# Tensor engine's last trip of the attention loop: the second pair of gate projections moved relative to the sample work

A Trainium2 kernel in raw Bass, reviewed for correctness before it was run.

## The reference

~~~python
import math
import jax
import jax.numpy as jnp
from jax import lax
import numpy as np
D_MODEL = 1024
BATCH = 1
SEQ = 256
DEPTH = 2
DEC_BATCH = 8
DEC_SEQ = 1
PAST_LEN = 2048
PAGE_SIZE = 128
RWKV_HEADS = 8
RWKV_HEAD_DIM = 64
RWKV_WIDTH = RWKV_HEADS * RWKV_HEAD_DIM
DECAY_LORA = 64
ICLR_LORA = 64
GATE_LORA = 128
GN_EPS = 64e-5
MLA_HEADS = 8
QK_NOPE_DIM = 64
QK_ROPE_DIM = 32
V_HEAD_DIM = 64
MLA_WIDTH = MLA_HEADS * V_HEAD_DIM
Q_LORA = 256
KV_LORA = 128
ROPE_THETA = 10000.0
MLA_SCALE = (QK_NOPE_DIM + QK_ROPE_DIM) ** -0.5
Q_BLOCK = 128
RWKV_PROJ = 3 * RWKV_WIDTH + DECAY_LORA + ICLR_LORA + GATE_LORA
MLA_PROJ = Q_LORA + KV_LORA + QK_ROPE_DIM
IN_PROJ = RWKV_PROJ + MLA_PROJ
MIX_WIDTH = RWKV_WIDTH + MLA_WIDTH
N_MEM = 256
MEM_HEADS = 4
MEM_HEAD_DIM = D_MODEL // MEM_HEADS
D_FF = 2816
RMS_EPS = 1e-6
kernel_name = 'hymba_rwkv7_mla_macaron_step'
def rmsnorm(x, g):
    xf = x.astype(jnp.float32)
    y = xf * lax.rsqrt(jnp.mean(xf * xf, axis=-1, keepdims=True) + RMS_EPS)
    return (y * g.astype(jnp.float32)).astype(x.dtype)
def swiglu_ffn(h, w_gate, w_up, w_down):
    return (jax.nn.silu(h @ w_gate) * (h @ w_up)) @ w_down
def rope(x, pos):
    half = QK_ROPE_DIM // 2
    inv_freq = ROPE_THETA ** (-jnp.arange(half, dtype=jnp.float32) / half)
    ang = pos.astype(jnp.float32)[:, None] * inv_freq[None, :]
    ang = ang.reshape((ang.shape[0],) + (1,) * (x.ndim - 3) + (half,))
    cos, sin = jnp.cos(ang), jnp.sin(ang)
    xf = x.astype(jnp.float32)
    x1, x2 = xf[..., :half], xf[..., half:]
    return jnp.concatenate([x1 * cos - x2 * sin, x1 * sin + x2 * cos], axis=-1).astype(x.dtype)
def token_shift(p, prev, mu):
    p_prev = jnp.concatenate([prev[:, None, :].astype(p.dtype), p[:, :-1]], axis=1)
    return p + (p_prev - p) * mu, p[:, -1]
def rwkv7_mix(p, s0, w0, w_up, a0, a_up, g_up, k_k, k_a, r_k, gn_w, gn_b):
    B, T, _ = p.shape
    H, N, W = RWKV_HEADS, RWKV_HEAD_DIM, RWKV_WIDTH
    o1 = 3 * W
    r = p[..., :W]
    k = p[..., W:2 * W]
    v = p[..., 2 * W:o1]
    wd = p[..., o1:o1 + DECAY_LORA]
    ad = p[..., o1 + DECAY_LORA:o1 + DECAY_LORA + ICLR_LORA]
    gd = p[..., o1 + DECAY_LORA + ICLR_LORA:]
    w_log = -jax.nn.softplus(-(w0 + jnp.tanh(wd) @ w_up)) - 0.5
    decay = jnp.exp(-jnp.exp(w_log.astype(jnp.float32)))
    a = jax.nn.sigmoid(a0 + ad @ a_up)
    g = jax.nn.sigmoid(gd) @ g_up
    heads = lambda t: t.astype(jnp.float32).reshape(B, T, H, N)
    kk = heads(k * k_k)
    kk = kk / jnp.maximum(jnp.linalg.norm(kk, axis=-1, keepdims=True), 1e-12)
    k = k * (1.0 + (a - 1.0) * k_a)
    r_h, k_h, v_h, a_h, w_h = heads(r), heads(k), heads(v), heads(a), heads(decay)
    b_h = kk * a_h
    def step(S, inp):
        r_t, w_t, k_t, v_t, kk_t, b_t = inp
        S_kk = jnp.einsum('bhvk,bhk->bhv', S, kk_t)
        S = S * w_t[:, :, None, :] - S_kk[..., None] * b_t[:, :, None, :] + v_t[..., None] * k_t[:, :, None, :]
        return S, jnp.einsum('bhvk,bhk->bhv', S, r_t)
    seq_first = lambda t: jnp.swapaxes(t, 0, 1)
    xs = (seq_first(r_h), seq_first(w_h), seq_first(k_h), seq_first(v_h), seq_first(kk), seq_first(b_h))
    s_last, o = lax.scan(step, s0.astype(jnp.float32), xs)
    o = seq_first(o)
    mean = jnp.mean(o, axis=-1, keepdims=True)
    var = jnp.mean(jnp.square(o - mean), axis=-1, keepdims=True)
    o = ((o - mean) * lax.rsqrt(var + GN_EPS)).reshape(B, T, W) * gn_w + gn_b
    bonus = jnp.sum(r_h * k_h * r_k, axis=-1, keepdims=True) * v_h
    out = (o + bonus.reshape(B, T, W)) * g
    return out.astype(p.dtype), s_last.astype(s0.dtype)
def mla_project(pm, pos, q_norm, w_uq, kv_norm, w_uk):
    B, T, _ = pm.shape
    c_q = rmsnorm(pm[..., :Q_LORA], q_norm)
    c_kv = rmsnorm(pm[..., Q_LORA:Q_LORA + KV_LORA], kv_norm)
    k_rope = rope(pm[..., Q_LORA + KV_LORA:], pos)
    q = (c_q @ w_uq).reshape(B, T, MLA_HEADS, QK_NOPE_DIM + QK_ROPE_DIM)
    q_rope = rope(q[..., QK_NOPE_DIM:], pos)
    q_lat = jnp.einsum('bthd,chd->bthc', q[..., :QK_NOPE_DIM], w_uk)
    return q_lat, q_rope, c_kv, k_rope
def mla_scores(q_lat, q_rope, c_kv, k_rope):
    s = jnp.einsum('bqhc,bkc->bhqk', q_lat, c_kv) + jnp.einsum('bqhr,bkr->bhqk', q_rope, k_rope)
    return s.astype(jnp.float32) * MLA_SCALE
def mla_attend_prompt(q_lat, q_rope, c_kv, k_rope):
    B, T, H, C = q_lat.shape
    nb = T // Q_BLOCK
    blocks = lambda t: jnp.moveaxis(t.reshape((B, nb, Q_BLOCK) + t.shape[2:]), 1, 0)
    k_pos = jnp.arange(T)
    def one_block(args):
        i, ql, qr = args
        s = mla_scores(ql, qr, c_kv, k_rope)
        q_pos = i * Q_BLOCK + jnp.arange(Q_BLOCK)
        s = jnp.where(k_pos[None, :] <= q_pos[:, None], s, -jnp.inf)
        pr = jax.nn.softmax(s, axis=-1).astype(c_kv.dtype)
        return jnp.einsum('bhqk,bkc->bqhc', pr, c_kv)
    o = lax.map(one_block, (jnp.arange(nb), blocks(q_lat), blocks(q_rope)))
    return jnp.moveaxis(o, 0, 1).reshape(B, T, H, C)
def mla_attend_sample(q_lat, q_rope, c_new, kr_new, ckv_past, kr_past):
    T = q_lat.shape[1]
    P = ckv_past.shape[1]
    s_past = mla_scores(q_lat, q_rope, ckv_past, kr_past)
    causal = jnp.tril(jnp.ones((T, T), dtype=bool))
    s_new = jnp.where(causal, mla_scores(q_lat, q_rope, c_new, kr_new), -jnp.inf)
    pr = jax.nn.softmax(jnp.concatenate([s_past, s_new], axis=-1), axis=-1).astype(c_new.dtype)
    return (jnp.einsum('bhqk,bkc->bqhc', pr[..., :P], ckv_past)
            + jnp.einsum('bhqk,bkc->bqhc', pr[..., P:], c_new))
def memory_kv(mem, g, w_k, w_v):
    m = rmsnorm(mem, g)
    shp = (mem.shape[0], mem.shape[1], MEM_HEADS, MEM_HEAD_DIM)
    return (m @ w_k).reshape(shp), (m @ w_v).reshape(shp)
def memory_cross_attend(h, mem_k, mem_v, w_q, w_o):
    B, T, _ = h.shape
    q = (h @ w_q).reshape(B, T, MEM_HEADS, MEM_HEAD_DIM)
    s = jnp.einsum('bthd,bmhd->bhtm', q, mem_k).astype(jnp.float32) * (MEM_HEAD_DIM ** -0.5)
    pr = jax.nn.softmax(s, axis=-1).astype(mem_v.dtype)
    return jnp.einsum('bhtm,bmhd->bthd', pr, mem_v).reshape(B, T, D_MODEL) @ w_o
def setup_inputs(seed: int = 0) -> dict:
    key = jax.random.key(seed)
    ks = iter(jax.random.split(key, 64))
    def nrm(shape, scale=1.0):
        return jax.random.normal(next(ks), shape, jnp.float32) * scale
    def gain(shape):
        return 1.0 + nrm(shape, 0.02)
    L, D = DEPTH, D_MODEL
    n_pages = PAST_LEN // PAGE_SIZE
    n_phys = (DEC_BATCH * n_pages * 5) // 4
    page_table = jax.random.permutation(next(ks), n_phys)[:DEC_BATCH * n_pages]
    page_table = page_table.reshape(DEC_BATCH, n_pages).astype(jnp.int32)
    return {
        'x_prompt': nrm((BATCH, SEQ, D)),
        'x_sample': nrm((DEC_BATCH, DEC_SEQ, D)),
        'cache_ckv': nrm((L, n_phys, PAGE_SIZE, KV_LORA)),
        'cache_krope': nrm((L, n_phys, PAGE_SIZE, QK_ROPE_DIM)),
        'state_wkv': nrm((L, DEC_BATCH, RWKV_HEADS, RWKV_HEAD_DIM, RWKV_HEAD_DIM), 0.3),
        'state_shift': nrm((L, DEC_BATCH, RWKV_PROJ)),
        'cache_mem_k': nrm((L, DEC_BATCH, N_MEM, MEM_HEADS, MEM_HEAD_DIM)),
        'cache_mem_v': nrm((L, DEC_BATCH, N_MEM, MEM_HEADS, MEM_HEAD_DIM)),
        'page_table': page_table,
        'mem_prompt': nrm((BATCH, N_MEM, D)),
        'norm_ffn1': gain((L, D)),
        'ffn1_w_gate': nrm((L, D, D_FF), D ** -0.5),
        'ffn1_w_up': nrm((L, D, D_FF), D ** -0.5),
        'ffn1_w_down': nrm((L, D_FF, D), D_FF ** -0.5),
        'norm_mix': gain((L, D)),
        'w_in': nrm((L, D, IN_PROJ), D ** -0.5),
        'shift_mu': jax.random.uniform(next(ks), (L, RWKV_PROJ), jnp.float32, 0.1, 0.9),
        'rwkv_w0': nrm((L, RWKV_WIDTH), 0.5),
        'rwkv_w_up': nrm((L, DECAY_LORA, RWKV_WIDTH), 0.5 * DECAY_LORA ** -0.5),
        'rwkv_a0': nrm((L, RWKV_WIDTH), 0.5),
        'rwkv_a_up': nrm((L, ICLR_LORA, RWKV_WIDTH), 0.5 * ICLR_LORA ** -0.5),
        'rwkv_g_up': nrm((L, GATE_LORA, RWKV_WIDTH), 2.0 * GATE_LORA ** -0.5),
        'rwkv_k_k': 0.85 + nrm((L, RWKV_WIDTH), 0.05),
        'rwkv_k_a': 1.0 + nrm((L, RWKV_WIDTH), 0.05),
        'rwkv_r_k': nrm((L, RWKV_HEADS, RWKV_HEAD_DIM), 0.1),
        'rwkv_gn_w': gain((L, RWKV_WIDTH)),
        'rwkv_gn_b': nrm((L, RWKV_WIDTH), 0.02),
        'mla_q_norm': gain((L, Q_LORA)),
        'mla_w_uq': nrm((L, Q_LORA, MLA_HEADS * (QK_NOPE_DIM + QK_ROPE_DIM)), Q_LORA ** -0.5),
        'mla_kv_norm': gain((L, KV_LORA)),
        'mla_w_uk': nrm((L, KV_LORA, MLA_HEADS, QK_NOPE_DIM), KV_LORA ** -0.5),
        'mla_w_uv': nrm((L, KV_LORA, MLA_HEADS, V_HEAD_DIM), KV_LORA ** -0.5),
        'w_out': nrm((L, MIX_WIDTH, D), MIX_WIDTH ** -0.5),
        'norm_cross': gain((L, D)),
        'norm_mem': gain((L, D)),
        'mem_w_q': nrm((L, D, D), D ** -0.5),
        'mem_w_k': nrm((L, D, D), D ** -0.5),
        'mem_w_v': nrm((L, D, D), D ** -0.5),
        'mem_w_o': nrm((L, D, D), D ** -0.5),
        'norm_ffn2': gain((L, D)),
        'ffn2_w_gate': nrm((L, D, D_FF), D ** -0.5),
        'ffn2_w_up': nrm((L, D, D_FF), D ** -0.5),
        'ffn2_w_down': nrm((L, D_FF, D), D_FF ** -0.5),
        'norm_final': gain((D,)),
    }
def reference(x_prompt, x_sample, cache_ckv, cache_krope, state_wkv, state_shift, cache_mem_k, cache_mem_v,
              page_table, mem_prompt,
              norm_ffn1, ffn1_w_gate, ffn1_w_up, ffn1_w_down, norm_mix, w_in, shift_mu,
              rwkv_w0, rwkv_w_up, rwkv_a0, rwkv_a_up, rwkv_g_up, rwkv_k_k, rwkv_k_a, rwkv_r_k, rwkv_gn_w, rwkv_gn_b,
              mla_q_norm, mla_w_uq, mla_kv_norm, mla_w_uk, mla_w_uv, w_out,
              norm_cross, norm_mem, mem_w_q, mem_w_k, mem_w_v, mem_w_o,
              norm_ffn2, ffn2_w_gate, ffn2_w_up, ffn2_w_down, norm_final):
    def trunk(x, pos, shift0, wkv0, mem_k, mem_v, attend):
        B, T, _ = x.shape
        ckvs, krs, wkvs, shifts = [], [], [], []
        for l in range(DEPTH):
            h = rmsnorm(x, norm_ffn1[l])
            x = x + 0.5 * swiglu_ffn(h, ffn1_w_gate[l], ffn1_w_up[l], ffn1_w_down[l])
            h = rmsnorm(x, norm_mix[l])
            proj = h @ w_in[l]
            p_rwkv, shift_last = token_shift(proj[..., :RWKV_PROJ], shift0[l], shift_mu[l])
            o_rwkv, wkv_last = rwkv7_mix(p_rwkv, wkv0[l], rwkv_w0[l], rwkv_w_up[l], rwkv_a0[l], rwkv_a_up[l],
                                         rwkv_g_up[l], rwkv_k_k[l], rwkv_k_a[l], rwkv_r_k[l],
                                         rwkv_gn_w[l], rwkv_gn_b[l])
            q_lat, q_rope, c_kv, k_rope = mla_project(proj[..., RWKV_PROJ:], pos, mla_q_norm[l], mla_w_uq[l],
                                                      mla_kv_norm[l], mla_w_uk[l])
            o_lat = attend(l, q_lat, q_rope, c_kv, k_rope)
            o_mla = jnp.einsum('bthc,chd->bthd', o_lat, mla_w_uv[l]).reshape(B, T, MLA_WIDTH)
            x = x + jnp.concatenate([o_rwkv, o_mla], axis=-1) @ w_out[l]
            h = rmsnorm(x, norm_cross[l])
            x = x + memory_cross_attend(h, mem_k[l], mem_v[l], mem_w_q[l], mem_w_o[l])
            h = rmsnorm(x, norm_ffn2[l])
            x = x + 0.5 * swiglu_ffn(h, ffn2_w_gate[l], ffn2_w_up[l], ffn2_w_down[l])
            ckvs.append(c_kv)
            krs.append(k_rope)
            wkvs.append(wkv_last)
            shifts.append(shift_last)
        return rmsnorm(x, norm_final), jnp.stack(ckvs), jnp.stack(krs), jnp.stack(wkvs), jnp.stack(shifts)
    Bp, Tp, _ = x_prompt.shape
    mem_k_list, mem_v_list = [], []
    for l in range(DEPTH):
        mk, mv = memory_kv(mem_prompt, norm_mem[l], mem_w_k[l], mem_w_v[l])
        mem_k_list.append(mk)
        mem_v_list.append(mv)
    new_mem_k_prompt = jnp.stack(mem_k_list)
    new_mem_v_prompt = jnp.stack(mem_v_list)
    y_prompt, new_ckv_prompt, new_krope_prompt, new_wkv_prompt, new_shift_prompt = trunk(
        x_prompt, jnp.arange(Tp),
        jnp.zeros((DEPTH, Bp, RWKV_PROJ), x_prompt.dtype),
        jnp.zeros((DEPTH, Bp, RWKV_HEADS, RWKV_HEAD_DIM, RWKV_HEAD_DIM), state_wkv.dtype),
        new_mem_k_prompt, new_mem_v_prompt,
        lambda l, ql, qr, c, k: mla_attend_prompt(ql, qr, c, k))
    Bd, Td, _ = x_sample.shape
    past_len = page_table.shape[1] * PAGE_SIZE
    def attend_sample(l, ql, qr, c, k):
        ckv_past = cache_ckv[l, page_table].reshape(Bd, past_len, KV_LORA)
        kr_past = cache_krope[l, page_table].reshape(Bd, past_len, QK_ROPE_DIM)
        return mla_attend_sample(ql, qr, c, k, ckv_past, kr_past)
    y_sample, new_ckv_sample, new_krope_sample, new_wkv_sample, new_shift_sample = trunk(
        x_sample, past_len + jnp.arange(Td), state_shift, state_wkv, cache_mem_k, cache_mem_v, attend_sample)
    return (y_prompt, y_sample, new_ckv_prompt, new_krope_prompt, new_wkv_prompt, new_shift_prompt,
            new_mem_k_prompt, new_mem_v_prompt, new_ckv_sample, new_krope_sample, new_wkv_sample, new_shift_sample)
_drawn_inputs = setup_inputs
def setup_inputs(seed=0):
    import zlib
    import numpy as np
    out = dict(_drawn_inputs(seed))
    spreads = {}
    factors = {'cache_krope': 3.705,
     'norm_ffn1': 3.015,
     'rwkv_k_k': 3.164,
     'rwkv_gn_w': 2.78,
     'rwkv_gn_b': 2.702,
     'mla_q_norm': 8.0,
     'mla_kv_norm': 3.182,
     'norm_cross': 8.0,
     'norm_mem': 2.871,
     'norm_ffn2': 5.306,
     'norm_final': 2.772}
    for name, (base, spread) in spreads.items():
        noise = np.random.default_rng([zlib.crc32(name.encode()), seed]).standard_normal(out[name].shape)
        drawn = base * np.exp(spread * noise) if base else spread * noise
        out[name] = jnp.asarray(drawn.astype(out[name].dtype))
    for name, factor in factors.items():
        out[name] = (out[name] * factor).astype(out[name].dtype)
    return out
~~~

## The kernel before

This version passed the check below.

Parts that the change does not touch are left out, as marked.

~~~python
from contextlib import ExitStack
import numpy as np
import concourse.bass as bass
from concourse import mybir
ALU = mybir.AluOpType
ACT = mybir.ActivationFunctionType
AX = mybir.AxisListType
F32 = mybir.dt.float32
I32 = mybir.dt.int32
P = 128
DEPTH, D, SEQ, NS = 2, 1024, 256, 8
NT = SEQ + NS
KD = D // P
FF = 2816
KF = FF // P
H, HD = 8, 64
NJ = H // 2
RW = 14
NOPE, ROPE, CL = 64, 32, 128
QT = 2
PAST, PAGE = 2048, 128
JS = PAST // P
REC = 2 * CL + ROPE
SLOTS = 4
CHUNK = 64
LEVELS = 6
MH, MD, NM = 4, 256, 256
MLA_SCALE = (NOPE + ROPE) ** -0.5
MEM_SCALE = MD ** -0.5
RMS_EPS, GN_EPS = 1e-6, 64e-5
DECAY_C = float(np.exp(-0.5))
NEG = -1e30
VEC = {}
# ... lines 34 to 37 left out
NV = sum(t for _, t in VEC.values())
CON = {}
# ... lines 40 to 43 left out
NC_ = sum(t for _, t in CON.values())
SW = {}
# ... lines 46 to 48 left out
NSW = sum(t for _, t in SW.values())
C_IN, C_OUT, C_Q, C_MEMK, C_MEMV, C_O = 0, 9, 13, 17, 21, 25
C_BLOCKS = 29
C_SLOTS = 2
C_EARLY = C_OUT + 2
SP_PAGES = 16
RECORDS = 4
LAG = 0
NEAR = 12
FIRST = 1
SCALED = ACT.Copy
GATE_BANKS = (1, 7, 5, 6)
MIXED = [12, 13, 4, 5, 6, 7, 0, 1, 2, 3, 8, 9, 10, 11]
EARLY = 3 * CHUNK
UNITS = [(0, 0, 4), (0, 4, 4)] + [(1, h, 2) for h in range(0, H, 2)]
# ... lines 64 to 90 left out
MILESTONES = {
# ... lines 92 to 98 left out
MILESTONE_OF = {name: shared for shared, names in MILESTONES.items() for name in names.split()}
# ... lines 100 to 120 left out
def build(nc, t, totals):
# ... lines 122 to 124 left out
    def signal(name):
# ... lines 126 to 129 left out
        if name not in signals:
            unit = 16 if "loaded" in name or "spread" in name or "stored" in name else 1
            signals[name] = Signal(name, ctx.enter_context(nc.semaphore(name)), totals.get(name, (0, 0)), where, unit)
        return signals[name]
    def sbuf(name, shape, dtype=F32):
        return ctx.enter_context(nc.sbuf_tensor(name, shape, dtype))
    with ctx:
        ctx.enter_context(nc.allow_non_contiguous_dma("small strided pieces"))
        bank = [ctx.enter_context(nc.psum_tensor(f"bank{i}", [P, 512], F32)) for i in range(8)]
# ... lines 139 to 154 left out
        ARENA = 25140
        arena = sbuf("arena", [P, ARENA])
        vec_dram = nc.dram_tensor("sample_vectors", (6, NS, H * HD), F32, kind="Internal").ap()
        out_dram = nc.dram_tensor("sample_outputs", (NS, H * HD), F32, kind="Internal").ap()
# ... lines 159 to 176 left out
        MIX = r.at
# ... lines 178 to 198 left out
        RECORDS_AT = r.at
# ... lines 200 to 224 left out
        AR = r.take(NJ, 2, SEQ)
# ... lines 226 to 229 left out
        MB = [r.take(2, NJ, 2, CHUNK) for _ in range(2)]
        MK = [r.take(2, NJ, 2, CHUNK) for _ in range(2)]
        Ml = [r.take(H, CHUNK) for _ in range(2)]
        X = [r.take(H, CHUNK) for _ in range(2)]
        XT = [r.take(H, CHUNK) for _ in range(2)]
        Y = [dinv.rearrange("p j t -> p (j t)")[:, 512 * T:512 * T + 512] for T in range(2)]
        U = [Kt.rearrange("p j t -> p (j t)")[:, 512 * T:512 * T + 512] for T in range(2)]
        G = [dex.rearrange("p j t -> p (j t)")[:, 512 * T:512 * T + 512] for T in range(2)]
        squared = p[:, 8:12, :].rearrange("p j t -> p (j t)")
        Zd = G[0]
        WT = [Ml[n // 2].rearrange("p m t -> p (m t)")[:, 256 * (n % 2):256 * (n % 2) + 256] for n in range(4)]
        Z = [None] + [a.rearrange("p m t -> p (m t)") for a in X]
# ... lines 242 to 250 left out
        S = r.take(32, HD)
# ... lines 252 to 280 left out
        KT = r.take(KD, NM)
        V = r.take(2, D)
# ... lines 283 to 296 left out
        SCORE_BANKS = (4, 5, 0, 1)
# ... lines 298 to 483 left out
        def _(pe):
# ... lines 485 to 535 left out
                _, slot, k = place(n)
                pe.wait_ge(*signal(f"block_loaded{slot}").at(k))
                return ring_c[:, slot, :]
            def project(first, tile, n, rhs, ready, width=NT, h=None):
                blk = first + tile // 2
                if tile % 2 == 0:
                    block_of(blk)
                w = ring_c[:, place(blk)[1], :].rearrange("p (u k n) -> p u k n", u=2, k=KD)
                for k in range(KD):
                    if h is not None and tile == 0:
                        pe.wait_ge(*signal("h_ready").at(h + k + 1))
                    last = mm(bank[n][:, 0:width], w[:, tile % 2, k, :], rhs[:, k, 0:width], k == 0, k == KD - 1)
                signal(ready).by(last)
                return last
            def gate(n):
                if n == 0:
                    pe.wait_ge(*signal("small_loaded").at(2))
                    pe.wait_ge(*signal("kr_ready").at(1))
                    pe.wait_ge(*signal("lora_ready").at(2))
                if n >= 2:
                    pe.wait_ge(*signal("wa_out").at(n - 1))
                i, j = n % 2, n // 2
                signal("wa_ready").by(mm(bank[6 + n % 2][:, 0:NT], sw("wa_up")[64 * i:64 * i + 64, j * P:j * P + P],
                                         lora[64 * i:64 * i + 64, :]))
            def key_norm(j):
                if j == 0:
                    pe.wait_ge(*signal("kk_squared").at(1))
                if j < 2:
                    pe.wait_ge(*signal("wa_out").at(7 + j))
                else:
                    pe.wait_ge(*signal("kk_norm_out").at(j - 1))
                signal("kk_norm").by(mm(bank[6 + j % 2][:, 0:NT], c("blk"), w2[:, j, :]))
            def mixing():
                pe.wait_ge(signal("constants_loaded").sem, 16)
                for n in range(18):
                    if n >= 4:
                        pe.wait_ge(*signal("proj_out").at(n - 3))
                    project(C_IN, n, n % 4, hT, "proj_ready", h=0)
                    if n == 0:
                        for u in range(2):
                            pe.wait_ge(*signal(f"part_added{u}").at(KD // 2))
                        sum_squares()
                    if n == 5:
                        pe.wait_ge(*signal("mla_sq_ready").at(2))
                        for k in range(QT):
                            last = mm(bank[4][:, 0:NT], ones[:], sq[:, k, :], k == 0, k == QT - 1)
                        signal("mla_sum_ready").by(last)
                        signal("mla_sum_ready").by(mm(bank[5][:, 0:NT], ones[:], sq[:, QT, :]))
                        pe.wait_ge(*signal("proj_out").at(4))
                        signal("rot_ready").by(mm(bank[6][:, 0:NT], c("rot"), kr_raw))
                    if 9 <= n < 13:
                        gate(2 * n - 18)
                        gate(2 * n - 17)
                    if n in (13, 15):
                        key_norm(n - 13)
                        key_norm(n - 12)
                pe.wait_ge(*signal("cq_ready").at(1))
                pe.wait_ge(*signal("proj_out").at(18))
                un = sw("uq_nope", a=QT, j=NJ, n=P)
                ur = sw("uq_rope", a=QT, j=2, n=P)
                for j in range(NJ):
                    for k in range(QT):
                        last = mm(bank[j][:, 0:NT], un[:, k, j, :], cq[:, k, :], k == 0, k == QT - 1)
                    signal("q_ready").by(last)
                pe.wait_ge(*signal("ckv_ready").at(1))
                for g in range(2):
                    for k in range(QT):
                        last = mm(bank[4 + g][:, 0:NT], ur[:, k, g, :], cq[:, k, :], k == 0, k == QT - 1)
                    signal("q_ready").by(last)
                pe.wait_ge(*signal("kk_norm_out").at(4))
                for T in range(2):
                    last = tp(bank[6][:, T * P:T * P + P], ckv[:, T * P:T * P + P])
                signal("ckv_turned").by(last)
                for g in range(2):
                    pe.wait_ge(*signal("q_out").at(NJ + g + 1))
                    signal("rot_ready").by(mm(bank[4 + g][:, 0:NT], c("rot"), qr_raw[:, g, :]))
                uk = sw("uk", j=NJ, n=CL)
                for h in range(H):
                    o0 = NOPE * (h % 2)
                    pe.wait_ge(*signal("q_out").at(min(NJ, h // 2 + 1) if h < 4 else NJ))
                    if h >= 4:
                        pe.wait_ge(*signal("qlat_out").at(h - 3))
                    signal("qlat_ready").by(mm(bank[h % 4][:, 0:NT], uk[o0:o0 + NOPE, h // 2, :],
                                               qn[o0:o0 + NOPE, h // 2, :]))
                pe.wait_ge(*signal("qr_ready").at(2))
                sel = c("sel", 4)
                spread = bank[7][:, 0:H * NS].rearrange("p (a g b) -> p a g b", a=2, g=4)
                for g in range(4):
                    last = mm(spread[:, :, g, :], sel[:, g, :], qr[:, :, SEQ:NT])
                signal("qs_ready").by(last)
                attention()
                uv = sw("uv")
                pe.wait_ge(*signal("olat_out").at(len(UNITS)))
                pe.wait_ge(*signal("sample_out").at(1))
                pe.wait_ge(*signal("gate_out").at(2))
                for j in range(NJ):
                    for o0 in (0, 1):
                        h = 2 * j + o0
                        last = mm(bank[j][HD * o0:HD * o0 + HD, 0:NT], uv[:, h * HD:h * HD + HD], olat[:, h, :])
                    signal("omla_ready").by(last)
            def attention():
                def prompt_scores(u):
                    qt, h0, nh = UNITS[u]
                    if u:
                        pe.wait_ge(*signal("score_out").at(u))
                    for i in range(nh):
                        h, n = h0 + i, (qt + 1) * P
                        out = bank[1][:, i * n:i * n + n]
                        mm(out, qlat[:, h, qt * P:qt * P + P], ckv[:, 0:n], True, False)
                        last = mm(out, qr[:, h // 4, qt * P:qt * P + P], kr_group[:, h % 4, 0:n], False, True)
                    signal("score_ready").by(last)
                def prompt_turn(u):
                    pe.wait_ge(*signal("prob_ready").at(u + 1))
                    if u:
                        pe.wait_ge(*signal("prob_t_out").at(u))
                    for i in range(4):
                        last = tp(bank[3][:, i * P:i * P + P], prob[:, u % 2, i * P:i * P + P])
                    signal("prob_t_ready").by(last)
                def prompt_values(u):
                    qt = UNITS[u][0]
                    pe.wait_ge(*signal("prob_t_out").at(u + 1))
                    if u:
                        pe.wait_ge(*signal("olat_out").at(u))
                    rhs = prob_t[:, u % 3, :]
                    if qt == 0:
                        last = mm(bank[5][:, 0:512], ckv_tok[:, 0, :], rhs)
                    else:
                        two = rhs.rearrange("p (h k q) -> p h k q", h=2, k=2)
                        for k in range(2):
                            last = mm(bank[5][:, 0:256], ckv_tok[:, k, :], two[:, :, k, :], k == 0, k == 1)
                    signal("olat_ready").by(last)
                def turn_vectors():
                    wait_apart(pe, signal("sv_ready").at(1))
                    wait_apart(pe, signal("prob_t_out").at(len(UNITS)))
                    for j in range(NJ):
                        last = tp(bank[3][0:6 * NS, j * P:j * P + P], sv[:, j, :, :].rearrange("p n b -> p (n b)"))
                    signal("sv_turned").by(last)
                def queries(b, what):
                    return what[:, :, b]
                def scores(b):
                    early = JS if b % RECORDS < 2 else NEAR
                    wait_apart(pe, signal(f"past_loaded{b % RECORDS}").at(early + NEAR * (b // RECORDS)))
                    if b >= 2:
                        far = (JS - NEAR) * (b // RECORDS + (b % RECORDS >= 2))
                        wait_apart(pe, signal(f"past_far_loaded{b % RECORDS}").at(far))
                    if b:
                        wait_apart(pe, signal("s_exp_ready").at(b))
                    for g in range(4):
                        mm(bank[0][32 * g:32 * g + H, 0:512], queries(SEQ + b, qlat),
                           pages(b, g)[:, :, 0:CL], True, False)
                    if b == 0:
                        pe.wait_ge(*signal("qs_out").at(1))
                    for q in range(4):
                        for g in range(4):
                            out = bank[0][32 * g:32 * g + H, 0:512].rearrange("p (j k) -> p j k", j=4)
                            last = mm(out[:, :, 32 * q:32 * q + 32], queries(b, qr_group[:, q]),
                                      pages(b, g)[:, :, 2 * CL:REC], False, q == 3)
                    signal("s_ready").by(last)
                def turn(b):
                    wait_apart(pe, signal("s_exp_ready").at(b + 1))
                    if b:
                        wait_apart(pe, signal("pt_out").at(b))
                    for i in range(4):
                        last = tp(bank[2][:, i * P:i * P + P], s_prob[:, b % 2, i * P:i * P + P])
                    signal("pt_ready").by(last)
                def values(b):
                    wait_apart(pe, signal("pt_out").at(b + 1))
                    if b:
                        wait_apart(pe, signal("o_rows").at(b))
                    for i in range(4):
                        for g in range(4):
                            last = mm(bank[4][32 * g:32 * g + H, 0:CL], s_pt[:, b % 2, 4 * i + g, :], pages(b, g)[:, i, CL:2 * CL],
                                      i == 0, i == 3)
                    signal("pv_ready").by(last)
                def gate_rows(first):
                    for j in (first, first + 1):
                        last = mm(bank[GATE_BANKS[j]][:, 0:NT], sw("g_up")[:, j * P:j * P + P], p[:, 13, :])
                    signal("gate_up").by(last)
                def fresh():
                    new = bank[6][0:NS, 0:H * NS]
                    mm(new, ckv[:, SEQ:NT], qlat[:, :, SEQ:NT], True, False)
                    mm(new, kr[:, SEQ:NT], qr_group[:, 0], False, True)
                    signal("snew_ready").by(tp(bank[6][0:NS, 128:128 + CL], ckv[:, SEQ:NT]))
                units = len(UNITS)
                pe.wait_ge(*signal("qlat_out").at(H))
                for m in range(NS + LAG):
                    b = m - LAG
                    if b >= 0:
                        scores(b)
                    if b == NS - 1:
                        fresh()
                        turn_vectors()
                    if m < units:
                        prompt_scores(m)
                    if 0 < m <= units:
                        prompt_turn(m - 1)
                    if m == units:
                        pe.wait_ge(*signal("score_out").at(units))
                        pe.wait_ge(*signal("gd_ready").at(1))
                        gate_rows(0)
                    if b >= 0:
                        turn(b)
                    if b == NS - 1:
                        tp(bank[0][0:NS, 0:P], s_bias)
                        signal("stats_turned").by(tp(bank[0][0:NS, P:2 * P], s_sum))
                    if 0 < m <= units:
                        prompt_values(m - 1)
                    if b >= 0:
                        values(b)
                pe.wait_ge(*signal("olat_out").at(units))
                gate_rows(2)
                wait_apart(pe, signal("s_weights").at(1))
                signal("weights_turned").by(
                    tp(bank[2][:, 2 * P:2 * P + NS], s_wide.rearrange("p g r h -> p (g r h)"), NS))
                pe.wait_ge(*signal("s_picked").at(1))
                wait_apart(pe, signal("o_rows").at(NS))
                out = bank[0][:, 0:NS * H]
                nc.tensor.matmul(out, s_tok, s_fresh.rearrange("p b h -> p (b h)"), start=True, stop=False,
                                 skip_group_check=True)
                for b in range(NS):
                    last = nc.tensor.matmul(out[:, b * H:b * H + H], s_o[:, b, :], s_pick[:, b, :], start=False,
                                            stop=b == NS - 1, skip_group_check=True)
                signal("s_mixed").by(last)
            def rwkv():
                pe.wait_ge(*signal("omla_out").at(NJ))
                solve()
                chunks()
            def add(out, lhsT, rhs, start=False, stop=False):
                return nc.tensor.matmul(out, lhsT, rhs, start=start, stop=stop, skip_group_check=True)
            def each_tile():
                return [(j, o, cc) for j in range(NJ) for o in range(2) for cc in range(2)]
            def rows_of(cc):
                return slice(CHUNK * cc, CHUNK * cc + CHUNK)
            def cols_of(m):
                return slice(CHUNK * m, CHUNK * m + CHUNK)
            def solve():
                def span(T, cc):
                    return slice(T * P + CHUNK * cc, T * P + CHUNK * cc + CHUNK)
                def pairs(T, b0, src):
                    for j, o, cc in each_tile():
                        out = bank[b0 + o][rows_of(cc), j * P:j * P + P].rearrange("p (a t) -> p a t", a=2)
                        last = mm(out, src[rows_of(o), j, span(T, cc)], AR[rows_of(o), j, :, span(T, cc)])
                    return last
                def against(T, b0):
                    for j, o, cc in each_tile():
                        last = mm(bank[b0 + o][rows_of(cc), cols_of(j)], AR[rows_of(o), j, 0, span(T, cc)],
                                  Bt[rows_of(o), j, span(T, cc)])
                    signal("at_ready").by(last)
                def turn(T, kind, b):
                    src = (AR[:, :, 0, :], Bt, Kt, p[:, 8:12, :])[kind]
                    for j in range(NJ):
                        last = tp(bank[b][:, j * P:j * P + P], src[:, j, T * P:T * P + P])
                    signal("tok_turned").by(last)
                wait_apart(pe, signal("operands_ready").at(1))
                signal("mb_ready").by(pairs(0, 0, Bt))
                against(0, 2)
                wait_apart(pe, signal("operands_ready").at(2))
                signal("mb_ready").by(pairs(1, 4, Bt))
                against(1, 6)
                wait_apart(pe, signal("mb_out").at(1))
                turn(0, 0, 0)
                turn(0, 3, 1)
                wait_apart(pe, signal("operands_ready").at(3))
                wait_apart(pe, signal("at_out").at(1))
                signal("mk_ready").by(pairs(0, 2, Kt))
                wait_apart(pe, signal("operands_ready").at(4))
                wait_apart(pe, signal("mb_out").at(2))
                signal("mk_ready").by(pairs(1, 4, Kt))
                wait_apart(pe, signal("at_out").at(2))
                turn(1, 0, 6)
                turn(1, 3, 7)
                def between(n):
                    if n >= 4:
                        wait_apart(pe, signal("rkr_ready").at(1))
                        for i in range(2):
                            if n == 5:
                                wait_apart(pe, signal("bonus_out").at(i + 1))
                            else:
                                wait_apart(pe, signal("tok_out").at(9 + i))
                            signal("bonus_ready").by(mm(bank[6 + i][:, 0:NT], c("blk"), bonus[:, 2 * (n - 4) + i, :]))
                    for i in range(2):
                        e = 2 * n + 3 + i
                        if n < 4:
                            wait_apart(pe, signal("tok_out").at(e - 2))
                        if n < 3:
                            turn(n - 1, 1 + i, 6 + i)
                        elif n == 3:
                            if i == 0:
                                wait_apart(pe, signal("mk_out").at(2))
                            for j, o, cc in each_tile():
                                h = 2 * j + o
                                last = mm(bank[6 + i][rows_of(cc), cols_of(h)], MK[i][rows_of(cc), o, j, 0, :],
                                          tok[i][rows_of(cc), 3, cols_of(h)])
                            signal("tok_turned").by(last)
                for n in range(1, LEVELS):
                    for T in range(2):
                        k = 2 * (n - 1) + T + 1
                        wait_apart(pe, signal("level_ready").at(k))
                        wait_apart(pe, signal("x_out").at(k))
                        if n == 1:
                            wait_apart(pe, signal("tok_out" if T == 0 else "mk_out").at(1))
                        for j, o, cc in each_tile():
                            m = NJ * o + j
                            last = mm(bank[3 * T][rows_of(cc), cols_of(m)], Ml[T][rows_of(cc), m, :],
                                      X[T][rows_of(cc), m, :])
                        signal("y_ready").by(last)
                    between(n)
                    for T in range(2):
                        k = 2 * (n - 1) + T + 1
                        wait_apart(pe, signal("y_out").at(k))
                        if n == 1:
                            wait_apart(pe, signal("tok_out").at(2))
                            wait_apart(pe, signal("mk_out").at(T + 1))
                            wait_apart(pe, signal("xt_begun").at(T + 1))
                        else:
                            wait_apart(pe, signal("xt_out").at(k - 2))
                        if n < LEVELS - 1:
                            for j, o, cc in each_tile():
                                m = NJ * o + j
                                last = mm(bank[3 * T + 1][rows_of(cc), cols_of(m)], XT[T][rows_of(cc), m, :],
                                          Y[T][rows_of(cc), cols_of(m)])
                            signal("x_ready").by(last)
                        for j, o, cc in each_tile():
                            m = NJ * o + j
                            last = mm(bank[3 * T + 2][rows_of(cc), cols_of(m)], Y[T][rows_of(cc), cols_of(m)],
                                      XT[T][rows_of(cc), m, :])
                        signal("xt_ready").by(last)
                for T in range(2):
                    wait_apart(pe, signal("xt_out").at(2 * (LEVELS - 2) + T + 1))
                    for j, o, cc in each_tile():
                        m, h = NJ * o + j, 2 * j + o
                        add(bank[3 * T][rows_of(cc), cols_of(h)], XT[T][rows_of(cc), m, :], G[T][rows_of(cc), cols_of(h)],
                            start=h == 0, stop=True)
                    for j, o, cc in each_tile():
                        m, h = NJ * o + j, 2 * j + o
                        last = mm(bank[3 * T + 1 + cc][rows_of(o), cols_of(j)], tok[T][rows_of(cc), 0, cols_of(h)],
                                  XT[T][rows_of(cc), m, :])
                    signal("wt_ready").by(last)
            def chunks():
                def outputs(n):
                    T, cc = n // 2, n % 2
                    out = bank[3 * T + 1 + cc]
                    if n:
                        for j in range(NJ):
                            add(out[:, cols_of(j)], Z[n][:, j * P:j * P + P], AR[:, j, 1, 64 * n:64 * n + 64], start=j == 0)
                    for j in range(NJ):
                        for o in range(2):
                            h = 2 * j + o
                            add(out[rows_of(o), cols_of(j)], U[T][rows_of(cc), cols_of(h)],
                                MB[T][rows_of(cc), o, j, 1, :], start=n == 0 and j == 0)
                            last = add(out[rows_of(o), cols_of(j)], tok[T][rows_of(cc), 3, cols_of(h)],
                                       MK[T][rows_of(cc), o, j, 1, :], stop=True)
                    signal("rwkv_ready").by(last)
                def columns(late):
                    return slice(EARLY, NT) if late else slice(0, EARLY)
                def centred(late):
                    n = columns(late)
                    width = n.stop - n.start
                    for j in range(NJ):
                        b, at = (3, j * width) if late else (j // 2, j % 2 * width)
                        last = mm(bank[b][:, at:at + width], c("cen"), oT[:, j, n])
                    signal("gn_centred").by(last)
                def variance(late):
                    n = columns(late)
                    width = n.stop - n.start
                    wait_apart(pe, signal("gn_squared").at(2 if late else 1))
                    sums = c("sum8", NJ)
                    for j in range(NJ):
                        last = mm(bank[0 if late else 2][0:H, 0:width], sums[:, j, :],
                                  squared[:, j * width:j * width + width], j == 0, j == NJ - 1)
                    signal("gn_variance").by(last)
                def spread(late):
                    n = columns(late)
                    width = n.stop - n.start
                    wait_apart(pe, signal("gn_rooted").at(2 if late else 1))
                    back = c("bc8", NJ)
                    for j in range(NJ):
                        b, at = (1, j * width) if late else ((2, 7)[j // 2], j % 2 * width)
                        last = mm(bank[b][:, at:at + width], back[0:H, j, :], r8[:, n])
                    signal("gn_spread").by(last)
                def new_keys(n):
                    T, cc = n // 2, n % 2
                    for j in range(NJ):
                        js = slice(j * P, j * P + P)
                        add(bank[6][:, js], tok[T][rows_of(cc), 2, js], tok[T][rows_of(cc), 3, js], start=j == 0)
                def state(n):
                    T, cc = n // 2, n % 2
                    for j in range(NJ):
                        js = slice(j * P, j * P + P)
                        last = add(bank[6][:, js], tok[T][rows_of(cc), 1, js], U[T][rows_of(cc), js], stop=True)
                    signal("z_ready").by(last)
                for n in range(4):
                    T, cc = n // 2, n % 2
                    if n:
                        wait_apart(pe, signal("z_out").at(n))
                        wait_apart(pe, signal("wt_out").at(T + 1))
                        for j in range(NJ):
                            last = add(bank[3 * T][rows_of(cc), j * P:j * P + P], WT[n][:, cols_of(j)],
                                       Z[n][:, j * P:j * P + P], stop=True)
                        signal("u_ready").by(last)
                    else:
                        wait_apart(pe, signal("bonus_out").at(4))
                    if n < 3:
                        new_keys(n)
                        wait_apart(pe, signal("u_out").at(n + 1))
                        state(n)
                        if n == 0:
                            wait_apart(pe, signal("wt_out").at(2))
                        outputs(n)
                wait_apart(pe, signal("rwkv_out").at(3))
                centred(False)
# ... lines 947 to 982 left out
            def cross():
                for n in range(KD):
# ... lines 985 to 990 left out
                    if n == 0:
                        pe.wait_ge(*signal("squares_added").at(KD))
                        pe.wait_ge(*signal("mix_added").at(KD))
                        sum_squares(5)
                units = [(qt, hp) for hp in range(2) for qt in range(2)]
                def sample_scores(b):
                    pe.wait_ge(*signal("mq_out").at(KD))
# ... lines 998 to 1008 left out
                def prompt_scores(u):
                    qt, hp = units[u]
                    pe.wait_ge(*signal("kt_out").at(4 if u < 2 else KD))
                    for i in range(2):
# ... lines 1013 to 1060 left out
                for n in range(8):
                    T = n % 2
# ... lines 1063 to 1112 left out
        def _(act):
# ... lines 1114 to 1130 left out
            def mixing():
# ... lines 1132 to 1175 left out
                def latents(u):
# ... lines 1177 to 1179 left out
                    run(olat[:, h0:h0 + nh, qt * P:qt * P + P],
                        bank[5][:, 0:n].rearrange("p (h q) -> p h q", h=nh), done="olat_out")
                def shares(b):
                    act.wait_ge(*signal("s_bias_ready").at(b + 1))
# ... lines 1184 to 1187 left out
                def decay_powers(T):
# ... lines 1189 to 1192 left out
                    run(din[:, :, cols], cum[:, :, cols], ACT.Exp, "decays_ready")
                def gate_rows(first):
                    act.wait_ge(*signal("gate_up").at(first // 2 + 1))
                    run(gate[:, first, :], bank[GATE_BANKS[first]][:, 0:NT])
                    run(gate[:, first + 1, :], bank[GATE_BANKS[first + 1]][:, 0:NT], done="gate_out")
                units = len(UNITS)
                for m in range(NS + LAG):
                    b = m - LAG
                    if b >= 0:
                        shares(b)
                    if b == NS - 1:
# ... lines 1204 to 1206 left out
                        run(s_share.rearrange("p a h -> p (a h)"), s_share.rearrange("p a h -> p (a h)"), ACT.Exp,
                            "s_shares")
                    if 0 < m <= units:
                        turned(m - 1)
                    if m < units:
                        exponentials(m)
                    if m == units:
                        decay_powers(0)
                    if b >= 0:
                        act.wait_ge(*signal("pv_ready").at(b + 1))
                        run(s_o[:, b, :], bank[4][:, 0:CL], done="o_rows")
                    if 0 < m <= units:
                        latents(m - 1)
                    if m == units:
                        gate_rows(0)
                    if m == 0:
                        act.wait_ge(*signal("logw_ready").at(1))
                        run(sv[:, :, 1, :], logw[:, :, SEQ:NT], ACT.Exp, "sv_decay")
                gate_rows(2)
                decay_powers(1)
                for j in range(NJ):
# ... lines 1228 to 1352 left out
        def _(dve):
# ... lines 1354 to 1415 left out
            def mixing():
# ... lines 1417 to 1532 left out
                def prepare(m):
# ... lines 1534 to 1540 left out
                    if m == 6:
# ... lines 1542 to 1546 left out
                        copy(sv[:, :, 0, :], rr[:, :, SEQ:NT], "sv_ready")
                units = len(UNITS)
                def sample_maxima(b):
                    dve.wait_ge(*signal("s_ready").at(b + 1))
# ... lines 1551 to 1553 left out
                for m in range(NS + LAG):
# ... lines 1555 to 1557 left out
                    if b == NS - 1:
# ... lines 1559 to 1565 left out
                        clear(s_wide.rearrange("p g r h -> p (g r h)"))
                    if FIRST <= m < units:
                        row_maxima(m)
                    if b >= 0:
# ... lines 1570 to 1572 left out
                        copy(s_pt[:, b % 2, :, :].rearrange("p (i g) h -> p i g h", i=4),
                             bank[2][:, 0:512].rearrange("p (i g r h) -> p i g r h", i=4, g=4, r=4)[:, :, :, 0, :],
                             "pt_out")
                    if m < min(units, FIRST):
                        row_maxima(m)
                    between(m)
                    if m == 0:
                        sample_maxima(1)
                    if m < units:
                        normalise(m)
                    prepare(m)
# ... lines 1584 to 1876 left out
def kernel(**inputs):
# ... lines 1878 to 1880 left out
    L = DEPTH
# ... lines 1882 to 1925 left out
    for _ in range(2):
        nc = bacc.Bacc("TRN2", target_bir_lowering=False, num_devices=1)
        t = {k: nc.dram_tensor(f"in_{k}", v.shape, mybir.dt.from_np(v.dtype), kind="ExternalInput").ap()
             for k, v in arrays.items()}
        t.update({k: nc.dram_tensor(f"out_{k}", s, F32, kind="ExternalOutput").ap() for k, s in outs.items()})
# ... lines 1931 to 1945 left out
~~~

## The change

The second half of the gate up-projection, `gate_rows(2)`, used to run on the tensor engine after the attention loop. The change issues it in the last trip, `b == NS - 1`, before `turn(b)`. PE would otherwise stand idle there, waiting for the last sample's exponentials. The wait on `olat_out` moves with it, so bank 5 is still drained before it is reused, and the softmax merge after the loop starts sooner.

~~~diff
--- before.py
+++ after.py
@@ -732,8 +732,11 @@
                     if m == units:
                         pe.wait_ge(*signal("score_out").at(units))
                         pe.wait_ge(*signal("gd_ready").at(1))
                         gate_rows(0)
+                    if b == NS - 1:
+                        pe.wait_ge(*signal("olat_out").at(units))
+                        gate_rows(2)
                     if b >= 0:
                         turn(b)
                     if b == NS - 1:
                         tp(bank[0][0:NS, 0:P], s_bias)
@@ -741,10 +744,8 @@
                     if 0 < m <= units:
                         prompt_values(m - 1)
                     if b >= 0:
                         values(b)
-                pe.wait_ge(*signal("olat_out").at(units))
-                gate_rows(2)
                 wait_apart(pe, signal("s_weights").at(1))
                 signal("weights_turned").by(
                     tp(bank[2][:, 2 * P:2 * P + NS], s_wide.rearrange("p g r h -> p (g r h)"), NS))
                 pe.wait_ge(*signal("s_picked").at(1))
~~~

## The check

The check is the build for the chip, then a run in the instruction-level simulator with its race detector on. The run must end, and the outputs must be finite and agree with the reference within bounds. The ways it can end:

A. it passes
B. a data race: two accesses to the same memory (SBUF, PSUM or DRAM) that nothing orders, a PSUM bank conflict among them
C. a semaphore race: a wait that different increments can meet, or an increment or clear that is not ordered with a wait and can change what the wait sees
D. deadlock or hang: instructions wait on each other for ever, whether the build finds the cycle, the simulator stops, or the run times out
E. NaN or inf turns up in an output or on the way
F. wrong values: finite, but they differ from the reference by more than the check allows
G. a read of memory that was never written or still holds another tile's data, or an access out of bounds
H. the build refuses the kernel: no space, an operand or instruction that the hardware rules do not allow, or a check of the builder such as low-precision accumulation
I. the chip stops the program with an error

## The review, before the run

**Trip numbers.** `UNITS` has 2 + 4 = 6 entries, `NS` = 8 and `LAG` = 0, so m runs 0..7 and b = m. `gate_rows(0)` runs at m = 6. The moved `gate_rows(2)` runs at m = 7. PE's order at m = 7 is now `scores(7)`, `fresh()`, `turn_vectors()`, the wait on `olat_out`, `gate_rows(2)`, `turn(7)`, the two statistics transposes, `values(7)`.

**Banks written.** `GATE_BANKS = (1, 7, 5, 6)`, so `gate_rows(2)` writes columns 0:264 of banks 5 and 6 on all partitions. 264 fp32 columns fit in one bank.

**Bank 5.** Its last earlier use is `prompt_values(5)` at m = 6, which ACT drains in `latents(5)` with `done="olat_out"`. The wait `signal("olat_out").at(units)` asks for 6, the full count. This is safe.

**Bank 6.** `fresh()` writes here in the same trip:
- `new = bank[6][0:NS, 0:H * NS]` takes rows 0:8, columns 0:64.
- `tp(bank[6][0:NS, 128:128 + CL], ckv[:, SEQ:NT])` takes columns 128:256.

Both regions lie inside the 264 columns that the gate matmul overwrites. They hold the new-token scores and the token-major latent, and another engine must copy them out after `snew_ready`.

PE's own writes are in program order. What matters is whether the reader has finished before the gate write. The waits PE meets between `snew_ready` and the write to bank 6 are:
- `sv_ready` at 1, from DVE's `prepare(6)`, in the trip before;
- `prob_t_out` at 6, from ACT's `turned(5)` at m = 6;
- `olat_out` at 6, from ACT's `latents(5)` at m = 6;
- nothing inside `gate_rows` itself.

All three come from the readers' m = 6 trip. The copy-out of `fresh()` appears to sit in DVE's `if b == NS - 1` block at m = 7, ahead of `clear(s_wide...)`, though those lines are left out. None of the three signals can then show that it is done.

In the old order, `turn(7)` waited for `s_exp_ready` 8 and `values(7)` for `pt_out` 8. DVE signals `pt_out` 8 after its `b == NS - 1` block, so that wait protected bank 6 although it names another buffer. The move puts the gate write ahead of it.

PE has only four short transposes between `snew_ready` and the gate matmuls, and the prompt signals are probably already up. The write to bank 6 can therefore land before or during DVE's reads. By the Trainium skill's PSUM page, a tensor-engine write and a vector read of one bank and quadrant at the same time is a collision, and rows 0:8 share quadrant 0. Even without an exact overlap, `s_tok` and the fresh scores could become gate values. The detector should report the unordered pair before any output is compared.

**The escape.** The only way out is that DVE reads the fresh block inside `prepare(6)` before it raises `sv_ready`. The five hidden lines there look to include a wait and the four remaining `sv` copies, so this is unlikely.

**Deadlock.** `olat_out` 6 needs `prompt_values(5)`, which PE issued at m = 6. ACT's m = 6 trip needs `pv_ready` 7 from `values(6)`, also already issued. There is no cycle.

**Counts.** `gate_up` still gets 2 increments per layer, in the order ACT's `gate_rows(0)` and `gate_rows(2)` expect. ACT reads banks 5 and 6 after its loop, behind `gate_up` 2. Safe.

**Operands.** `p[:, 13, :]` is covered by `gd_ready` at m = 6 and `g_up` was loaded earlier. Safe.

**Banks 0, 2, 3 and 4.** The moved code does not touch them, and their waits are unchanged.

**Numerics and build.** The matmuls are the same, with the same shapes and dtypes. Nothing new for the builder to refuse.

**Least trusted place:** the moved `gate_rows(2)` writing bank 6 straight after `fresh()`, guarded only by `olat_out`.

A 4%, B 90%, C 1%, D 1%, E 0.5%, F 2.5%, G 0.5%, H 0.3%, I 0.2%.

Forecast: B

## The result

The version failed with a data race.

~~~text
PsumBankConflict: PSUM bank conflict (core 0): DVE READ(bank6) and the earlier PE WRITE(bank6) both use PSUM bank 6, partitions 0-31, and nothing orders them: the earlier instruction is PE instruction #1095 and engine DVE is only synchronized with PE instructions through #1089. Two engines may not access one 2048-byte PSUM bank within the same 32-partition quadrant at the same time, reads included and whether or not their bytes overlap (here partitions 0-127 on PE and 0-7 on DVE): the bank is one single-ported RAM per partition and the hardware does not arbitrate. On trn2 the NEFF runs to completion and NRT reports TRAINIUM_NC_ERROR_TYPE_PSUM_COLLISION (NRT_EXEC_COMPLETED_WITH_ERR, code 1004), a colliding read can return corrupted data and a colliding Activation or DVE write is mostly dropped; measured for every pairing of a PE write, an Activation read or write and a DVE read or write in one block, clean across quadrants and across banks. Order the two with a semaphore wait, or put them on different banks. (neuron-cc's scheduler fences such pairs, in a pass concourse does not run; Tile serializes the accesses to each PSUM bank.)
Prior Instruction I-2963 :  PE Matmult out=[dt.float32@bank6_set:[[512, 128], [1, 264]]] in=[dt.float32@arena_set+3432:[[25140, 128], [1, 264]], dt.float32@small_set+3456:[[3584, 128], [1, 128]]] start_tensor_calc=True stop_tensor_calc=True tile_size=(128, 128) tile_position=(0, 0)  update:S[tensor_milestones]++1
Current Instruction I-7130 : DVE TensorTensor wait:S[tensor_milestones]>=R[DVE_tmp_7127] out=[dt.float32@arena_set+5810:[[25140, 8], [1, 64]]] in=[dt.float32@bank6_set:[[512, 8], [1, 64]], dt.float32@con_set:[[3256, 8], [0, 8], [1, 8]]] op=AluOpType.mult  update:S[dve_step]++1
~~~

## The repair

A later version passed the same check. Against the failing version:

~~~diff
--- before.py
+++ after.py
@@ -51,19 +51,19 @@
 C_BLOCKS = 29
 C_SLOTS = 2
 C_EARLY = C_OUT + 2
 SP_PAGES = 16
 RECORDS = 4
 LAG = 0
 NEAR = 12
 FIRST = 1
 SCALED = ACT.Copy
-GATE_BANKS = (1, 7, 5, 6)
+GATE_BANKS = (1, 7, 5, 1)
 MIXED = [12, 13, 4, 5, 6, 7, 0, 1, 2, 3, 8, 9, 10, 11]
 EARLY = 3 * CHUNK
 UNITS = [(0, 0, 4), (0, 4, 4)] + [(1, h, 2) for h in range(0, H, 2)]
 class Signal:
     def __init__(self, name, sem, total, where, unit):
         self.name, self.sem, self.unit, self.where = name, sem, unit, where
         self.base, self.per = total
         self.count = {"before": 0, "layer": 0, "after": 0}
     def by(self, instruction, times=1):
@@ -729,18 +729,19 @@
                         prompt_scores(m)
                     if 0 < m <= units:
                         prompt_turn(m - 1)
                     if m == units:
                         pe.wait_ge(*signal("score_out").at(units))
                         pe.wait_ge(*signal("gd_ready").at(1))
                         gate_rows(0)
                     if b == NS - 1:
                         pe.wait_ge(*signal("olat_out").at(units))
+                        pe.wait_ge(*signal("gate_out").at(1))
                         gate_rows(2)
                     if b >= 0:
                         turn(b)
                     if b == NS - 1:
                         tp(bank[0][0:NS, 0:P], s_bias)
                         signal("stats_turned").by(tp(bank[0][0:NS, P:2 * P], s_sum))
                     if 0 < m <= units:
                         prompt_values(m - 1)
                     if b >= 0:
~~~

## Which parts matter

Each of these was run through the same check:

- only the part of the repair at lines 60 to 60 (from `GATE_BANKS = (1, 7, 5, 6)`) of the failing version: failed with a data race ("PsumBankConflict: PSUM bank conflict (core 0): PE WRITE(bank1) and the earlier Activation READ(bank1) both use PSUM bank 1, partitions 0-31, and nothing orders them: the earlier instruction is Activation instruction #117 and engine PE is only synchronized with Activation instructions through #116. Two engines may not access one 2048-byte PSUM bank within the same 32-partition quadrant at the same time, reads included and whether or not their bytes overlap (here partitions 0-127 on Activation and 0-127 on PE): the bank is one single-ported RAM per partiti")
- only the part of the repair at lines 738 to 738 (from `gate_rows(2)`) of the failing version: failed with a data race, as before

## Why

**The fault.** The moved lines are, in PE's trip `b == NS - 1`:

- `pe.wait_ge(*signal("olat_out").at(units))`
- `gate_rows(2)`

With `GATE_BANKS = (1, 7, 5, 6)`, `gate_rows(2)` writes `bank[...][:, 0:NT]` of banks 5 and 6: 264 columns on 128 partitions. Earlier in the same trip `fresh()` put the new-token scores in bank 6, rows 0:8, columns 0:64, and a turned latent in columns 128:256. Its final transpose raises `snew_ready`. The second gate matmul covers both regions.

**How the message arises.** The prior instruction is the bank 6 matmul of `gate_rows(2)`. It writes `[[512, 128], [1, 264]]`, with weights from `small_set` and an update of `tensor_milestones`. The current one is a DVE multiply of `bank6_set:[[512, 8], [1, 64]]`, exactly the shape of `new`, by an 8×8 constant repeated eight times.

The numbers fit if only matmuls and transposes are counted. After the `snew_ready` transpose come four transposes in `turn_vectors()`, then the bank 5 gate matmul, then the bank 6 one. That is six steps, and 1089 + 6 = 1095. So DVE is ordered behind `snew_ready` and no further, and nothing makes PE wait for DVE's read.

Between the `snew_ready` transpose and the bank 6 matmul, PE waits for `sv_ready` 1, `prob_t_out` 6 and `olat_out` 6. The last is ACT's, raised by `latents`, and none of them orders the DVE multiply. The tool names the gate write as the earlier of the two; in that order the scores are overwritten before DVE reads them.

**Why the earlier order passed.** There `gate_rows(2)` followed `values(7)`, which waits for `pt_out` 8 from DVE. That wait names another buffer. It covers bank 6 if DVE's reads precede its eighth `pt_out` copy. The passing check agrees with this, but the source line of the multiply would be needed to prove it.

**The repair.** It has two parts, and both are needed.

- `GATE_BANKS = (1, 7, 5, 1)` takes the fourth gate block out of bank 6. PE then has no write to bank 6 in `attention()` after `fresh()`. ACT's `gate_rows` indexes the same tuple, so it follows.
- `pe.wait_ge(*signal("gate_out").at(1))` makes bank 1 safe to use a second time. `gate_rows(0)` already put block 0 there, and ACT copies it out with `run(gate[:, first, :], bank[GATE_BANKS[first]][:, 0:NT])`. The next copy raises `gate_out`. ACT's copies come in that order, so `gate_out` 1 covers the bank 1 read.

The runs of the parts decide it. With the tuple alone, the conflict moved to PE's write of bank 1 against ACT #117, with PE ordered only through #116. That matches ACT's order at m = 6: `latents(5)` raises `olat_out` 6, and the first copy of `gate_rows(0)` comes next. With the wait alone it failed as before, because `gate_out` is ACT's signal and says nothing about DVE's read of bank 6.

Together they cure the fault: one access pair is gone and the other is truly ordered. The new wait cannot close a cycle. ACT's first `gate_out` needs `gate_up` 1, which PE issued at m = 6, a trip before it waits.

**Not settled.** The tool stops at the first pair. The read of the turned latent in columns 128:256, whose engine and place are in lines left out, may have had the same fault.

## On a chip

It can fail there too, depending on timing. The Trainium skill's PSUM page says that a TensorE write and a VectorE read of one bank and quadrant at once raise a collision with status 1004 and mostly give the reader wrong data. Even without an overlap in time, the code's columns 0:264 cover the scores in 0:64, so a gate write that lands first hands DVE gate values in place of scores.

## The review in hindsight

The review was right, in letter and in place. The deciding step was to list every wait PE meets between `snew_ready` and the bank 6 write, and to ask of each which engine raised it and on which trip. That showed that, of the two banks written, `olat_out` protects bank 5 and not bank 6.

It also pointed to `pt_out` 8, a wait that names another buffer, as what the old order had leaned on; the evidence fits this but does not prove it.

It named the PE and DVE pair and predicted that the detector would stop the run first. It kept one escape open, a DVE read before `sv_ready`. The tool closed that by showing DVE's read after the gate write with nothing ordering the two.

One thing is loose: "All three come from the readers' m = 6 trip" reads as if ACT were among the readers of bank 6, while the one reported reader is DVE. The conclusion does not depend on it.

## What to carry to other kernels

When work moves earlier on one engine, list the waits it used to stand behind, including those that name another buffer, and check which of them were protecting the banks it writes. A wait that moves with the work covers no more than what its signalling engine had finished, or had itself waited for, when it signalled: `olat_out` from ACT freed bank 5 and said nothing about DVE's reads of bank 6. When the cure is another bank, find that bank's last accesses by the other engines as well, since here the bank change alone only moved the conflict to bank 1.
